# A change to a kernel

A Trainium2 kernel in raw Bass. Each change is traced through the code before it is run; then its result is given, and at the end why.

## The inputs

From the reference program:

~~~python
D_MODEL = 1024
BATCH = 1
SEQ = 256
DEPTH = 2
GRID_W = 64
MEM_LEN = 256
HEAD_DIM = 64
DA_HEADS = 4
DA_VDIM = 2 * HEAD_DIM
DA_QK = DA_HEADS * 2 * HEAD_DIM
DA_V = DA_HEADS * DA_VDIM
Q_BLOCK = 128
NA_HEADS = 8
NA_W = NA_HEADS * HEAD_DIM
NA_WIN_ROWS = 8
NA_WIN_COLS = 16
NA_QCOLS = 16
NA_KCOLS = 32
SC_W = 512
SC_K = 3
N_BRANCH = 3
BRANCH_W = 512
IN_SPLITS = (DA_QK, DA_QK, DA_V, NA_W, NA_W, NA_W, SC_W, SC_W, SC_W, N_BRANCH * D_MODEL)
IN_COLS = 7680
XA_HEADS = 4
XA_DIM = D_MODEL // XA_HEADS
D_FF = 2816
FFN_K = 3
ROPE_THETA = 10000.0
LN_EPS = 1e-5
D_MIX = D_MODEL
GLA_HEADS = 4
GLA_DK = 64
GLA_DV = 128
GLA_QK = GLA_HEADS * GLA_DK
GLA_WIDTH = GLA_HEADS * GLA_DV
GLA_LOWRANK = 16
GLA_TAU = 16.0
GLA_CHUNK = 64
SSD_HEADS = 8
SSD_HEADDIM = 64
SSD_WIDTH = SSD_HEADS * SSD_HEADDIM
SSD_GROUPS = 2
SSD_STATE = 64
SSD_BC = SSD_GROUPS * SSD_STATE
SSD_CONV = 4
SSD_CONV_DIM = SSD_WIDTH + 2 * SSD_BC
SSD_CHUNK = 128
D_FF_2 = 3584
N_EXPERTS = 8
TOP_K = 2
EPS = 1e-6
def setup_inputs(seed=0):
    out = dict(first_inputs(seed))
    for name, value in second_inputs(seed + 1).items():
        if name != "x":
            out[name + "_2"] = value
    return out
def setup_inputs(seed=0):
    import zlib
    import numpy as np
    out = dict(_drawn_inputs(seed))
    spreads = {}
    factors = {'lam_q1': 3.766,
     'lam_q2': 4.191,
     'lam_k2': 5.825,
     'subln_g': 8.0,
     'rpb': 8.0,
     'ffn_conv_b': 7.385,
     'norm1_w_2': 3.745,
     'gla_a_b_2': 5.076,
     'gla_norm_w_2': 8.0,
     'conv_b_2': 6.269,
     'ssd_norm_w_2': 26.762,
     'norm2_w_2': 3.473,
     'final_norm_w_2': 23.072,
     'd_skip_2': 30.057}
    for name, (base, spread) in spreads.items():
        noise = np.random.default_rng([zlib.crc32(name.encode()), seed]).standard_normal(out[name].shape)
        drawn = base * np.exp(spread * noise) if base else spread * noise
        out[name] = __import__('jax').numpy.asarray(drawn.astype(out[name].dtype))
    for name, factor in factors.items():
        out[name] = (out[name] * factor).astype(out[name].dtype)
    return out
~~~

## The kernel

This version passes the check below. Parts that the changes do not touch are left out, as marked.

~~~python
import math
from contextlib import ExitStack, contextmanager
import numpy as np
import concourse.bass as bass
from concourse import mybir
F32 = mybir.dt.float32
F32R = mybir.dt.float32r
ALU = mybir.AluOpType
ACT = mybir.ActivationFunctionType
AX = mybir.AxisListType
P = 128
TOK = 256
D = 1024
KD = D // P
# ... lines 15 to 17 left out
CH = 2048
CW = CH // KD
# ... lines 20 to 22 left out
ETILES = EC // P
# ... lines 24 to 33 left out
    def __init__(self, eng, own, given=()):
        self.eng, self.own, self.last = eng, own, own
        self.here, self.followed = {s.name: 1 for s in given}, set()
    def now(self, sem):
        return self.here.get(sem.name, 0)
    def bump(self, sem, by=1):
        self.followed.add(sem.name)
        self.here[sem.name] = self.here.get(sem.name, 0) + by
    def next(self, sem, by=1):
        self.bump(sem, by)
        return self.now(sem)
    def count(self, sem):
        self.last = sem if sem is not None else self.own
        self.bump(self.last)
        return self.last
# ... lines 49 to 58 left out
C_ID, C_ROT, C_COS, C_SIN, C_TRI, C_BAN, C_DIAG, C_WIN, C_HALF, C_EPS1, C_EPS2, C_ONE, C_IOTA = (
    0, 128, 256, 512, 768, 896, 1024, 1152, 1216, 1218, 1219, 1220, 1221)
C_ALL = C_IOTA + P
A_LNG, A_LNB, A_SUB, A_SCW, A_FF, A_LAM0, A_LAM1, A_LAMV = 0, 24, 48, 49, 61, 149, 150, 151
A_ALL = A_LAMV + 256
B_N1, B_N2, B_ADA, B_AB, B_GN, B_CW, B_CB, B_DTB, B_ALOG, B_DS, B_SN = 0, 8, 16, 64, 66, 67, 91, 97, 105, 113, 117
# ... lines 65 to 95 left out
def program(nc, io):
    w_in, w_branch, w_mix, xa_q, xa_kv, xa_o, ffn_in, ffn_out = (
        io[n] for n in ("w_in", "w_branch", "w_mix_out", "xa_q", "xa_kv", "xa_o", "ffn_w_in", "ffn_w_out"))
    with ExitStack() as ctx:
        def sb(name, *shape, dt=F32):
            return ctx.enter_context(nc.sbuf_tensor(name, [P, *shape], dt))
        def sem(name):
            return ctx.enter_context(nc.semaphore(name))
        def tiles(ap, k):
            return ap.rearrange("p (k t) -> p k t", k=k)
        def spread(ap, k):
            return ap.rearrange("p (o t) -> p o t", o=1).broadcast_to([P, k, ap.shape[1]])
        ring_head = sb("ring_head", 6, CH)
        xT = sb("xT", KD, TOK)
        work = sb("work", 2 * CH)
        yT = tiles(work[:, 0:CH], KD)
        merged = tiles(work[:, CH:2 * CH], KD)
        bias = work[:, 0:3072].rearrange("p (h j c) -> p h j c", h=8, j=6)
        memT = sb("memT", KD, TOK)
        kb = sb("kb", 4, TOK)
# ... lines 116 to 120 left out
        probs = sb("probs", 2, 512)
        const = sb("const", C_ALL)
        ones = sb("ones", P)
# ... lines 124 to 126 left out
        std = sb("std", TOK)
# ... lines 128 to 137 left out
        dta, route, second = (sb(n, 2, 8) for n in ("dta", "route", "second"))
        cumt = sb("cumt", 24)
# ... lines 140 to 148 left out
        with ExitStack() as loads:
            ring_tail = in_scope(loads, "ring_tail", SLOTS - 6, CH)
            with ExitStack() as mixer:
                qa, ka, qb, gb, gc, hc = (in_scope(mixer, n, 4, TOK) for n in ("qa", "ka", "qb", "gb", "gc", "hc"))
                va, vb = (in_scope(mixer, n, 2, 512) for n in ("va", "vb"))
                qhalf = [[in_scope(mixer, f"qhalf{a}{m}", 4, TOK) for m in range(2)] for a in range(2)]
# ... lines 155 to 164 left out
        ident = const[:, C_ID:C_ID + P]
        rot = const[:, C_ROT:C_ROT + P]
        tri = const[:, C_TRI:C_TRI + P]
        half = [const[:, C_HALF + m:C_HALF + m + 1] for m in range(2)]
        eps1, eps2, one = (const[:, c:c + 1] for c in (C_EPS1, C_EPS2, C_ONE))
        banks = ctx.enter_context(nc.psum_tensor("bank", [P, 8, 512], F32))
        bank = [banks[:, b, :] for b in range(8)]
        alr = scores[:, 1, 0:TOK]
        half_kv = probsT[:, :, :, :, :].rearrange("p a b c t -> p (a b c t)")
        qe = [tiles(half_kv[:, 512 * m:512 * m + 512], 2) for m in range(2)]
# ... lines 175 to 182 stand in the diff
        seg = flat[:, CH:2 * CH].rearrange("p (c h t) -> p c h t", c=2, h=8)
        xw = kb[:, 0:2, :].rearrange("p k t -> p (k t)")
        dtraw, dtabs, dt, aexp, wtail = (small[:, c:c + n] for c, n in ((0, 16), (16, 16), (32, 16), (48, 8), (56, 8)))
        logit, best, placef, pair = small[:, 0:16], small[:, 16:32], small[:, 32:48], small[:, 48:56]
        htok = work[:, CH:2 * CH].rearrange("p (t d) -> p t d", t=2)
        ye = memT[:, 4:8, :].rearrange("p k t -> p (k t)")
        select, weigh = (tiles(kb[:, i, :], 2) for i in range(2))
        esilu, eact = flat[:, 0:EC], flat[:, 1024:1024 + EC]
        both = tiles(banks[:, 6:8, :].rearrange("p b c -> p (b c)")[:, 0:EC], ETILES)
# ... lines 192 to 195 left out
        bank_full = [sem(f"bank_full{b}") for b in range(8)]
        bank_free = [sem(f"bank_free{b}") for b in range(8)]
        tensor_step, vector_step, scalar_step, pool_step = (sem(n + "_step") for n in ("tensor", "vector", "scalar", "pool"))
        inputs_in, mem_in, par_in, bias_in, par2_in = (sem(n) for n in ("inputs_in", "mem_in", "par_in", "bias_in", "par2_in"))
        windows_out = sem("windows_out")
        x_ready, y_ready, mean_ready, centred = sem("x_ready"), sem("y_ready"), sem("mean_ready"), sem("centred")
        x_pieces, y_pieces = sem("x_pieces"), sem("y_pieces")
# ... lines 203 to 207 left out
        heads_ready, merged_ready, lam_dot, lam_exp = sem("heads_ready"), sem("merged_ready"), sem("lam_dot"), sem("lam_exp")
# ... lines 209 to 219 left out
            "part_hi", "part_done", "gate_silu", "turn_ready", "turned", "eact_hi_ready", "eact_ready"))
        gather_full, gather_hi, gather_free = sem("gather_full"), sem("gather_hi"), sem("gather_free")
# ... lines 222 to 234 stand in the diff
            return (7 + 2 * c) % SLOTS
        def fills(u):
            return range(4 * (u // 3) + u % 3, 4 * (u // 3) + u % 3 + 1 + u % 3 // 2)
        def gate_rows(k):
            n, br = (k - 12) // 3, (0, 2, 1)[(k - 12) % 3]
# ... lines 240 to 246 stand in the diff
                with f.trip(per):
                    up(1, 2 * i + 1)
# ... lines 249 to 400 left out
        def _(pe):
            f = Follow(pe, tensor_step, free)
            turn, spent = [0], []
            def mm(out, lhsT, rhs, start, stop, done=None, **kw):
                ins = nc.tensor.matmul(out, lhsT, rhs, start=start, stop=stop, **kw)
                if done is not None:
                    ins.then_inc(f.count(done), 1)
                elif spent:
                    ins.then_inc(f.count(w_used[spent.pop()]), 1)
            def chunk(k=KD, n=CW, slot=None, pieces=1):
                s = turn[0] % SLOTS if slot is None else slot
                turn[0] += 1
                pe.wait_ge(w_loaded[s], f.next(w_loaded[s], 16 * pieces))
                return tiles(ring(s)[:, 0:k * n], k), s
            def open_bank(b):
                pe.wait_ge(bank_free[b], f.now(bank_free[b]))
                f.bump(bank_free[b])
            def piece(t, pieces, ready):
                if t == 6:
                    pe.wait_ge(ready, f.next(ready))
                elif t % 2 == 0:
                    pe.wait_ge(pieces, f.next(pieces))
            def by_features(b, x, w, k, done, normed=False):
# ... lines 424 to 430 stand in the diff
                w, s = chunk(k)
                open_bank(b)
                by_features(b, x, w, k, bank_full[b], normed)
                spent.append(s)
            def tokens(b, x):
                w, s = chunk()
                open_bank(b)
                for j in range(2):
                    for t in range(KD):
                        mm(bank[b][:, j * CW:(j + 1) * CW], x[:, t, j * P:(j + 1) * P], w[:, t, :],
                           t == 0, t == KD - 1, bank_full[b] if (j, t) == (1, KD - 1) else None)
                spent.append(s)
# ... lines 443 to 452 left out
            def taken(b):
                pe.wait_ge(bank_free[b], f.now(bank_free[b]))
# ... lines 455 to 533 left out
            for l in range(DEPTH):
                with f.trip(LAYER1):
# ... lines 536 to 650 left out
                    f.bump(x_ready)
                    ffn(FF1 // CW, FFN1_TRIP)
# ... lines 653 to 656 left out
            f.bump(x_ready)
            f.bump(x_pieces, 3)
# ... lines 659 to 684 stand in the diff
                    for j in range(4):
                        ins = nc.tensor.transpose(bank[2 + t][:, j * P:(j + 1) * P], qb[:, j, t * P:(t + 1) * P], ident)
                    ins.then_inc(f.count(bank_full[2 + t]), 1)
# ... lines 688 to 711 stand in the diff
                        h = 2 * j + m
                        for a in range(2):
                            at = m * TOK + a * P
                            mm(bank[j][:, at:at + P], va[:, a, h * P:(h + 1) * P], att[:, a, h, :], True, False,
                               skip_group_check=True)
                            for n in range(max(1, 2 * a), 2 * a + 2):
# ... lines 718 to 767 stand in the diff
                var_piece(3)
                spread_rstd()
                if l == 0:
                    ffn(FF2 // CW, FFN2_TRIP)
                else:
                    w, s = chunk(KD, 8)
                    open_bank(0)
# ... lines 775 to 781 left out
                    for q in range(4):
                        open_bank(4 + q)
                        for i in range(4):
                            ins = nc.tensor.transpose(bank[4 + q][:, i * P:(i + 1) * P],
# ... lines 786 to 885 left out
        def _(dve):
# ... lines 887 to 889 left out
            def pairs(b):
                return tiles(bank[b][:, :], 2)
            def take(b, dst, src=None):
                dve.wait_ge(bank_full[b], f.next(bank_full[b]))
                v.tensor_copy(dst, pairs(b) if src is None else src).then_inc(f.count(bank_free[b]), 1)
# ... lines 895 to 1095 left out
            def rms_gain(l, which, done=None):
                v.scalar_tensor_tensor(gain[:, :], mods[:, l, 24 * which + 8:24 * which + 16], 1.0,
                                       par2[l][:, 8 * which:8 * which + 8], ALU.add, ALU.mult).then_inc(f.count(done), 1)
            def add_gated(l, which, n, b, done):
                for i in range(2):
                    k = 2 * n + i
                    v.scalar_tensor_tensor(xT[:, k, :], pairs(b)[:, i, :], mods[:, l, 24 * which + 16 + k:24 * which + 17 + k],
                                           xT[:, k, :], ALU.mult, ALU.add).then_inc(f.count(done if i else vector_step), 1)
            dve.wait_ge(par2_in, f.next(par2_in, 80))
            for l in range(DEPTH):
                v.tensor_tensor(mods[:, l, :], mods[:, l, :], par2[l][:, B_ADA:B_ADA + 48], ALU.add).then_inc(f.count(vector_step), 1)
            for l in range(DEPTH):
                p2 = par2[l]
# ... lines 1109 to 1121 stand in the diff
                for tap in (3, 2, 1, 0):
                    s = 3 - tap
                    for j in range(6):
                        w = p2[:, B_CW + 6 * tap + j:B_CW + 6 * tap + j + 1]
                        if s == 0:
                            ins = v.tensor_scalar(dst[j], raw[j], w, p2[:, B_CB + j:B_CB + j + 1], ALU.mult, ALU.add)
                        else:
# ... lines 1129 to 1138 stand in the diff
                v.scalar_tensor_tensor(dt, dtraw, 0.0, dtabs, ALU.max, ALU.add).then_inc(f.count(vector_step), 1)
                dve.wait_ge(f.last, f.now(f.last))
                v.scalar_tensor_tensor(dta[:, :, :], tiles(dt, 2), -1.0, spread(aexp, 2), ALU.mult, ALU.mult).then_inc(f.count(dta_ready), 1)
                dve.wait_ge(decay_ln, f.next(decay_ln))
                v.scalar_tensor_tensor(z, z, 0.0, tiles(scores[:, 0, :], 2), ALU.min, ALU.subtract).then_inc(f.count(vector_step), 1)
# ... lines 1144 to 1146 left out
                run = probs[:, 0, :].rearrange("p (n c) -> p n c", c=64)
                zc = z.rearrange("p j (n c) -> p (j n) c", c=64)
                for n in range(8):
                    ins = v.tensor_tensor_scan(run[:, n, :], one.to_broadcast([P, 64]), zc[:, n, :], 0.0, ALU.mult, ALU.add)
                ins.then_inc(f.count(vector_step), 1)
# ... lines 1152 to 1157 stand in the diff
                v.scalar_tensor_tensor(qs, qa[:, 0:2, :], 0.125, grow2, ALU.mult, ALU.mult).then_inc(f.count(vector_step), 1)
                v.tensor_tensor(ke, qa[:, 2:4, :], shrink, ALU.mult).then_inc(f.count(vector_step), 1)
                dve.wait_ge(f.last, f.now(f.last))
                for m in range(2):
# ... lines 1162 to 1210 stand in the diff
                dve.wait_ge(bank_full[1], f.next(bank_full[1]))
                for c in range(2):
# ... lines 1213 to 1246 stand in the diff
                    if l == 0 and n in (1, 2):
                        split_low(n - 1, n - 1)
                rms_gain(l, 1)
                normed(xT, gain, mods[:, l, 24:32] if l == 0 else None)
                if l == 0:
                    dense(lambda p, i: f.bump(gate_full[p]), FF2 // CW, FFN2_TRIP)
                else:
                    take(0, tiles(logit, 2), tiles(bank[0][:, 0:16], 2))
# ... lines 1255 to 1261 left out
                    v.tensor_tensor(pair[:, 0:2], b2[:, :, 1], b2[:, :, 0], ALU.subtract).then_inc(f.count(route_in), 1)
# ... lines 1263 to 1369 left out
        def _(eng):
            f = Follow(eng, scalar_step, free)
            a = nc.scalar
            def take(b, dst, src=None):
                eng.wait_ge(bank_full[b], f.next(bank_full[b]))
                a.copy(dst, tiles(bank[b][:, :], 2) if src is None else src).then_inc(f.count(bank_free[b]), 1)
# ... lines 1376 to 1436 left out
            for _ in range(DEPTH):
                with f.trip(LAYER1):
# ... lines 1439 to 1483 left out
                    for k in range(KD):
                        ins = a.activation(xT[:, k, :], yT[:, k, :], ACT.Identity, bias=par[:, A_LNB + 8 + k:A_LNB + 9 + k])
                    ins.then_inc(f.count(x_ready), 1)
                    def silu_conv(p):
                        eng.wait_ge(conv_ready[p], f.next(conv_ready[p]))
                        a.activation(silu[:, p, :, :], conva[:, p, :, :], ACT.Silu).then_inc(f.count(silu_ready[p]), 1)
# ... lines 1490 to 1492 left out
            def silu_gate(p):
                a.activation(silu[:, p, :, :], tiles(bank[2 * p][:, :], 2), ACT.Silu).then_inc(f.count(silu_ready[p]), 1)
            f.bump(x_ready, -1)
            for l in range(DEPTH):
                if l == 0:
                    norm(eps2, xT, x_ready, False)
                else:
                    norm(eps2, xT, added, True, (0, 2))
                biased(yT, mods[:, l, 0:8], y_pieces, y_ready)
                eng.wait_ge(conv_in, f.next(conv_in))
# ... lines 1503 to 1537 stand in the diff
                if l == 0:
                    biased(x_hi, mods[:, l, 24:32], x_hi_ready, x_hi_ready)
                    dense(silu_gate, FF2 // CW, FFN2_TRIP)
                else:
                    biased(yT, mods[:, l, 24:32], y_pieces, y_ready)
                    eng.wait_ge(route_in, f.next(route_in))
                    a.activation(pair[:, 0:2], pair[:, 0:2], ACT.Exp).then_inc(f.count(pair_exp), 1)
                    for q in range(4):
                        take(4 + q, htok[:, q // 2, 512 * (q % 2):512 * (q % 2) + 512], bank[4 + q][:, :])
                    def high(c, done):
                        kind, step, i = PARTS[c]
                        n = 2 * EC if kind != "down" else D * (min(2 * i + 2, ETILES) - 2 * i)
                        if done > 0:
                            eng.wait_ge(part_done, done)
# ... lines 1552 to 1647 left out
        for at, value in ((B_N1, columns(np.asarray(i["norm1_w_2"])[l])), (B_N2, columns(np.asarray(i["norm2_w_2"])[l])),
                          (B_ADA, columns(np.asarray(i["ada_b_2"])[l])), (B_AB, columns(np.asarray(i["gla_a_b_2"])[l])),
                          (B_GN, columns(np.asarray(i["gla_norm_w_2"])[l])), (B_CW, columns(np.asarray(i["conv_w_2"])[l])),
                          (B_CB, columns(np.asarray(i["conv_b_2"])[l])), (B_DTB, rows(np.asarray(i["dt_bias_2"])[l])),
                          (B_ALOG, rows(np.asarray(i["a_log_2"])[l])),
                          (B_DS, columns(np.repeat(np.asarray(i["d_skip_2"])[l], 64))),
# ... lines 1654 to 1660 left out
def kernel(**inputs):
# ... lines 1662 to 1665 left out
    io = {n: nc.dram_tensor(f"in_{n}", a.shape, F32, kind="ExternalInput").ap() for n, a in arrays.items()}
    io["out"] = nc.dram_tensor("outT", (D, TOK), F32, kind="ExternalOutput").ap()
    io["windows"] = nc.dram_tensor("windows", (DEPTH, 64, 8, 7, 127), F32, kind="Internal").ap()
# ... lines 1669 to 1671 left out
~~~

## The check

Each version is built for the chip and then run in the instruction-level simulator with its race detector on. The run must end, and the outputs must be finite and agree with the reference within bounds. A version can fail by a data race, a semaphore race, a deadlock, NaN or inf, wrong values, a read of memory that it has not written, or a refusal by the build. The simulator fills memory that was never written with NaN and refuses most reads of bytes that still belong to an earlier tile. The race detector takes semaphore waits and drains, with what follows from them, as order. Queue order serves between TensorE's matmuls and transposes, except in the row-tile case below; on another engine it does not order a compute instruction's write after an earlier compute instruction's read, whatever the distance. It also counts as data races, when nothing orders them, two engines on one PSUM bank and 32-partition quadrant, reads included; two matmuls from different row tiles of one tiling mode into one bank and quadrant; and two Pool instructions in which different Q7 cores both read or both write the same 16 partitions, the cores being counted from each operand's start partition. A wait on an engine's compute instruction covers its earlier compute instructions. Most reads of SBUF or PSUM bytes last written under another tensor's name are refused, padding included.

## Change 1, to the kernel above

~~~diff
--- before.py
+++ after.py
@@ -175,8 +175,9 @@
         ke, ktail = (tiles(half_kv[:, c:c + 512], 2) for c in (1024, 1536))
         ktok = [hc[:, 2 * m:2 * m + 2, :] for m in range(2)]
         att = flat[:, 4096:5120].rearrange("p (a h t) -> p a h t", a=2, h=4)
-        states = work[:, 0:768].rearrange("p (n j v) -> p n j v", n=3, j=2)
-        cmg, btok, state = tiles(work[:, 768:1280], 2), work[:, 1280:1408], work[:, 1408:1920]
+        spare = [[qhalf[a][m][:, :, :].rearrange("p k t -> p (k t)") for m in range(2)] for a in range(2)]
+        states = spare[0][0][:, 0:768].rearrange("p (n j v) -> p n j v", n=3, j=2)
+        cmg, btok, state = tiles(spare[0][1][:, 0:512], 2), spare[0][1][:, 512:640], spare[1][0][:, 0:512]
         osq = memT[:, 4:8, :]
         cme = memT[:, 0:4, :].rearrange("p k t -> p (k t)").rearrange("p (h t) -> p h t", h=8)
         cumr, ecum = flat[:, 0:CH], flat[:, 5120:6144]
@@ -222,13 +223,14 @@
         ffn_summed, out_done = sem("ffn_summed"), sem("out_done")
         alr_ready, decay_in, decay_exp, decay_ln, cum_ready, cum_exp, gla_in = (sem(n) for n in (
             "alr_ready", "decay_in", "decay_exp", "decay_ln", "cum_ready", "cum_exp", "gla_in"))
-        normed_sq, normed_std = sem("normed_sq"), sem("normed_std")
+        normed_sq, normed_sum, normed_std, normed_inv, dt_in, gates_in = (sem(n) for n in (
+            "normed_sq", "normed_sum", "normed_std", "normed_inv", "dt_in", "gates_in"))
         conv_in, conv_silu, dt_ln, dta_ready, seg_ready, seg_exp, ssd_in, state_in = (sem(n) for n in (
             "conv_in", "conv_silu", "dt_ln", "dta_ready", "seg_ready", "seg_exp", "ssd_in", "state_in"))
         back_full, back_free, result_full, result_free, part_taken = (sem(n) for n in (
             "back_full", "back_free", "result_full", "result_free", "part_taken"))
-        proj_ready, pair_exp, pair_ready, route_in, chosen_ready, crowd_ready, select_ready, final_step = (sem(n) for n in (
-            "proj_ready", "pair_exp", "pair_ready", "route_in", "chosen_ready", "crowd_ready", "select_ready", "final_step"))
+        pair_exp, pair_ready, route_in, chosen_ready, crowd_ready, select_ready, final_step = (sem(n) for n in (
+            "pair_exp", "pair_ready", "route_in", "chosen_ready", "crowd_ready", "select_ready", "final_step"))
         free = w_used + bank_free + [result_free, down_done]
         block = ctx.enter_context(nc.Block())
         def ada_slot(c):
@@ -240,7 +242,7 @@
             return 8 * br + 2 * n
         def kpn(w):
             return w.rearrange("(k p) n -> p k n", p=P)
-        cuts = [[(1536, 16), (2832, 8)]] + [[(c, CW)] for c in (0, 256, 2064, 2320, 2576, 512, 768, 1024, 1280, 1552, 1808)]
+        cuts = [[(c, CW)] for c in (2064, 2320, 2576)] + [[(1536, 16), (2832, 8)]] + [[(c, CW)] for c in (0, 256, 512, 768, 1552, 1808, 1024, 1280)]
         def ffn_steps(up, down, n, engine, per, f):
             up(0, 0)
             for i in range((n - 1) // 2):
@@ -424,7 +426,7 @@
                 for j in range(2):
                     for t in range(k):
                         if normed and j == 0:
-                            piece(t, x_pieces, x_ready)
+                            piece(t, *((y_pieces, y_ready) if x is yT else (x_pieces, x_ready)))
                         mm(bank[b][:, j * TOK:(j + 1) * TOK], w[:, t, j * P:(j + 1) * P], x[:, t, :],
                            t == 0, t == k - 1, done if (j, t) == (1, k - 1) else None)
             def features(b, x, k=KD, normed=False):
@@ -659,26 +661,37 @@
             for l in range(DEPTH):
                 turn[0] = 0
                 norm_var((0, 2) if l else (4, 6))
+                for b in range(3):
+                    features(b, yT, normed=b == 0)
                 w, s = chunk(KD, 24, pieces=2)
                 open_bank(3)
                 for t in range(KD):
-                    piece(t, y_pieces, y_ready)
                     mm(bank[3][0:16, 0:TOK], w[:, t, 0:16], yT[:, t, :], t == 0, t == KD - 1)
                 for j in range(2):
                     for t in range(KD):
                         mm(bank[3][:, TOK + 8 * j:TOK + 8 * j + 8], yT[:, t, j * P:(j + 1) * P], w[:, t, 16:24],
                            t == 0, t == KD - 1, bank_full[3] if (j, t) == (1, KD - 1) else None)
                 spent.append(s)
-                for b in (0, 1, 2, 3, 0):
+                for b in range(2):
                     features(b, yT)
-                open_bank(1)
+                taken(3)
+                open_bank(2)
                 for j in range(2):
-                    mm(bank[1][:, j * TOK:(j + 1) * TOK], kb[0:16, 2 + l, j * P:(j + 1) * P], alr[0:16, :], True, True,
-                       bank_full[1] if j else None)
-                for b in (2, 3):
-                    tokens(b, yT)
-                for b in range(4):
-                    features(b, yT)
+                    mm(bank[2][:, j * TOK:(j + 1) * TOK], kb[0:16, 2 + l, j * P:(j + 1) * P], alr[0:16, :], True, True,
+                       bank_full[2] if j else None)
+                tokens(6, yT)
+                pe.wait_ge(dta_ready, f.next(dta_ready))
+                open_bank(5)
+                for c in range(2):
+                    mm(bank[5][:, 8 * c:8 * c + 8], tri, dta[:, c, :], True, True)
+                mm(bank[5][:, 16:24], ones[:, :], dta[:, 0, :], True, True, bank_full[5])
+                for q in range(4):
+                    open_bank(q)
+                    for i in range(4):
+                        c, h = q // 2, 4 * (q % 2) + i
+                        mm(bank[q][:, i * P:(i + 1) * P], dta[:, c, h:h + 1].to_broadcast([P, P]), tri, True, True,
+                           bank_full[q] if i == 3 else None)
+                tokens(7, yT)
                 pe.wait_ge(conv_silu, f.next(conv_silu))
                 for t in range(2):
                     open_bank(2 + t)
@@ -688,24 +701,37 @@
                 open_bank(1)
                 nc.tensor.transpose(bank[1][:, 0:P], ka[:, 0, 0:P], ident).then_inc(f.count(bank_full[1]), 1)
                 pe.wait_ge(gla_in, f.next(gla_in))
-                open_bank(1)
+                open_bank(0)
                 for t in range(2):
                     for j in range(2):
-                        ins = nc.tensor.transpose(bank[1][:, (2 * t + j) * P:(2 * t + j + 1) * P], ktail[:, j, t * P:(t + 1) * P], ident)
-                ins.then_inc(f.count(bank_full[1]), 1)
+                        ins = nc.tensor.transpose(bank[0][:, (2 * t + j) * P:(2 * t + j + 1) * P], ktail[:, j, t * P:(t + 1) * P], ident)
+                ins.then_inc(f.count(bank_full[0]), 1)
                 for a in range(2):
                     open_bank(2 + a)
                     for h in range(4):
                         mm(bank[2 + a][:, h * P:(h + 1) * P], ke[:, h // 2, a * P:(a + 1) * P],
                            qe[h % 2][:, h // 2, a * P:(a + 1) * P], True, True, bank_full[2 + a] if h == 3 else None)
-                taken(1)
+                pe.wait_ge(ssd_in, f.next(ssd_in))
+                open_bank(1)
+                for c in range(2):
+                    for g in range(2):
+                        mm(bank[1][:, (2 * c + g) * P:(2 * c + g + 1) * P], ka[:, 0, c * P:(c + 1) * P], cmg[:, g, c * P:(c + 1) * P],
+                           True, True, bank_full[1] if (c, g) == (1, 1) else None)
+                features(6, yT)
+                taken(0)
+                taken(7)
                 for j in range(2):
-                    open_bank(j)
+                    open_bank(4 + j)
                     for n in range(3):
                         for m in range(2):
                             h = 2 * j + m
-                            mm(bank[j][64 * m:64 * m + 64, n * P:(n + 1) * P], ktok[n % 2][:, n // 2, h * 64:h * 64 + 64],
-                               va[:, n // 2, h * P:(h + 1) * P], True, True, bank_full[j] if (n, m) == (2, 1) else None)
+                            mm(bank[4 + j][64 * m:64 * m + 64, n * P:(n + 1) * P], ktok[n % 2][:, n // 2, h * 64:h * 64 + 64],
+                               va[:, n // 2, h * P:(h + 1) * P], True, True, bank_full[4 + j] if (n, m) == (2, 1) else None)
+                pe.wait_ge(state_in, f.next(state_in))
+                open_bank(2)
+                mm(bank[2][:, :], btok, xw, True, True, bank_full[2])
+                features(7, yT)
+                taken(5)
                 for j in range(2):
                     open_bank(j)
                     for m in range(2):
@@ -718,50 +744,61 @@
                                 at = m * TOK + n * 64
                                 mm(bank[j][:, at:at + 64], states[:, n - 1, j, :], qe[m][:, j, n * 64:n * 64 + 64],
                                    False, n == 2 * a + 1, bank_full[j] if (m, n) == (1, 3) else None, skip_group_check=True)
-                pe.wait_ge(normed_sq, f.next(normed_sq))
-                for j in range(2):
-                    open_bank(4 + j)
-                    for m in range(2):
-                        mm(bank[4 + j][:, m * TOK:(m + 1) * TOK], ones[:, :], osq[:, 2 * j + m, :], True, True,
-                           bank_full[4 + j] if m else None)
-                pe.wait_ge(dta_ready, f.next(dta_ready))
-                for q in range(4):
-                    open_bank(q)
-                    for i in range(4):
-                        c, h = q // 2, 4 * (q % 2) + i
-                        mm(bank[q][:, i * P:(i + 1) * P], dta[:, c, h:h + 1].to_broadcast([P, P]), tri, True, True,
-                           bank_full[q] if i == 3 else None)
-                open_bank(0)
-                for c in range(2):
-                    mm(bank[0][:, 8 * c:8 * c + 8], tri, dta[:, c, :], True, True)
-                mm(bank[0][:, 16:24], ones[:, :], dta[:, 0, :], True, True, bank_full[0])
-                pe.wait_ge(ssd_in, f.next(ssd_in))
-                open_bank(1)
-                for c in range(2):
-                    for g in range(2):
-                        mm(bank[1][:, (2 * c + g) * P:(2 * c + g + 1) * P], ka[:, 0, c * P:(c + 1) * P], cmg[:, g, c * P:(c + 1) * P],
-                           True, True, bank_full[1] if (c, g) == (1, 1) else None)
-                pe.wait_ge(state_in, f.next(state_in))
-                open_bank(2)
-                mm(bank[2][:, :], btok, xw, True, True, bank_full[2])
                 pe.wait_ge(pair_ready, f.next(pair_ready))
                 for j in range(2):
-                    open_bank(j)
+                    open_bank(2 + j)
                     for i in range(2):
                         for m in range(2):
                             h = 4 * j + 2 * i + m
                             for c in range(2):
-                                out = bank[j][64 * m:64 * m + 64, i * TOK + c * P:i * TOK + (c + 1) * P]
+                                out = bank[2 + j][64 * m:64 * m + 64, i * TOK + c * P:i * TOK + (c + 1) * P]
                                 mm(out, vb[:, c, h * 64:h * 64 + 64], seg[:, c, h, :], True, c == 0, skip_group_check=True)
                             mm(out, state[:, h * 64:h * 64 + 64], cme[:, h, :], False, True,
-                               bank_full[j] if (i, m) == (1, 1) else None, skip_group_check=True)
+                               bank_full[2 + j] if (i, m) == (1, 1) else None, skip_group_check=True)
+                features(6, yT)
                 pe.wait_ge(normed_sq, f.next(normed_sq))
-                open_bank(4)
-                for j in range(4):
-                    mm(bank[4][:, 0:TOK], ones[:, :], hc[:, j, :], j == 0, j == 3, bank_full[4] if j == 3 else None)
+                for h in range(4):
+                    for t in range(2):
+                        mm(bank[4][:, 2 * h + t:2 * h + t + 1], osq[:, h, t * P:(t + 1) * P], ones[:, 0:1], True, True,
+                           normed_sum if (h, t) == (3, 1) else None)
+                pe.wait_ge(normed_sq, f.next(normed_sq))
+                taken(2)
+                for t in range(2):
+                    for j in range(4):
+                        mm(bank[2][:, t:t + 1], hc[:, j, t * P:(t + 1) * P], ones[:, 0:1], j == 0, j == 3,
+                           normed_sum if (j, t) == (3, 1) else None)
+                pe.wait_ge(normed_inv, f.next(normed_inv))
+                for j in range(2):
+                    open_bank(4 + j)
+                    for i in range(4):
+                        mm(bank[4 + j][:, i * P:(i + 1) * P], std[:, 16 + 4 * j + i:17 + 4 * j + i].to_broadcast([P, P]), ident, True, True,
+                           bank_full[4 + j] if i == 3 else None)
+                pe.wait_ge(normed_inv, f.next(normed_inv))
+                open_bank(3)
+                for t in range(2):
+                    mm(bank[3][:, t * P:(t + 1) * P], std[:, 24 + t:25 + t].to_broadcast([P, P]), ident, True, True,
+                       bank_full[3] if t else None)
+                features(7, yT)
+                def half_out(n, w, tops, begin, done=None):
+                    for t in tops:
+                        for j in range(2):
+                            last = done is not None and (t, j) == (tops[-1], 1)
+                            mm(bank[n][:, j * TOK:(j + 1) * TOK], w[:, t, j * P:(j + 1) * P], merged[:, t, :],
+                               begin and (t, j) == (tops[0], 0), done is not None and t == tops[-1], done if last else None,
+                               skip_group_check=True)
+                pe.wait_ge(merged_ready, f.next(merged_ready))
+                outs = []
+                for n in range(2):
+                    outs.append(chunk())
+                    open_bank(n)
+                    half_out(n, outs[n][0], range(4, 8), True)
                 pe.wait_ge(merged_ready, f.next(merged_ready))
                 for n in range(4):
-                    features(n, merged)
+                    if n < 2:
+                        half_out(n, outs[n][0], range(4), False, bank_full[n])
+                        spent.append(outs[n][1])
+                    else:
+                        features(n, merged)
                     f.bump(bank_free[n], -1)
                     if n:
                         var_piece(n - 1)
@@ -1109,13 +1146,8 @@
                 dve.wait_ge(f.last, f.now(f.last))
                 rms_gain(l, 0)
                 normed(xT, gain)
-                dve.wait_ge(bank_full[3], f.next(bank_full[3]))
-                v.tensor_tensor(tiles(dtraw, 2), tiles(bank[3][:, TOK:TOK + 16], 2), spread(p2[:, B_DTB:B_DTB + 8], 2), ALU.add).then_inc(f.count(vector_step), 1)
-                dve.wait_ge(f.last, f.now(f.last))
-                v.scalar_tensor_tensor(dtabs, dtraw, -1.0, dtraw, ALU.mult, ALU.max).then_inc(f.count(vector_step), 1)
-                v.tensor_copy(alr[0:16, :], bank[3][0:16, 0:TOK]).then_inc(f.count(bank_free[3]), 1)
-                for c, dst in enumerate([qa[:, 0:2, :], qa[:, 2:4, :], hc[:, 0:2, :], hc[:, 2:4, :], kb[:, 0:2, :]]):
-                    take(c % 4, dst)
+                for c, dst in enumerate([hc[:, 0:2, :], hc[:, 2:4, :], kb[:, 0:2, :]]):
+                    take(c, dst)
                 dve.wait_ge(f.last, f.now(f.last))
                 raw = [hc[:, j, :] for j in range(4)] + [kb[:, j, :] for j in range(2)]
                 dst = [qb[:, j, :] for j in range(4)] + [ka[:, j, :] for j in range(2)]
@@ -1129,10 +1161,17 @@
                             ins = v.scalar_tensor_tensor(dst[j][:, s:TOK], raw[j][:, 0:TOK - s], w, dst[j][:, s:TOK], ALU.mult, ALU.add)
                     ins.then_inc(f.count(conv_in if tap == 0 else vector_step), 1)
                     dve.wait_ge(f.last, f.now(f.last))
-                dve.wait_ge(bank_full[1], f.next(bank_full[1]))
+                dve.wait_ge(bank_full[3], f.next(bank_full[3]))
+                v.tensor_tensor(tiles(dtraw, 2), tiles(bank[3][:, TOK:TOK + 16], 2), spread(p2[:, B_DTB:B_DTB + 8], 2), ALU.add).then_inc(f.count(vector_step), 1)
+                dve.wait_ge(f.last, f.now(f.last))
+                v.scalar_tensor_tensor(dtabs, dtraw, -1.0, dtraw, ALU.mult, ALU.max).then_inc(f.count(dt_in), 1)
+                v.tensor_copy(alr[0:16, :], bank[3][0:16, 0:TOK]).then_inc(f.count(bank_free[3]), 1)
+                for c in range(2):
+                    take(c, qa[:, 2 * c:2 * c + 2, :])
+                dve.wait_ge(bank_full[2], f.next(bank_full[2]))
                 z = ka[:, 2:4, :]
                 for j in range(2):
-                    v.tensor_scalar(z[:, j, :], pairs(1)[:, j, :], p2[:, B_AB + j:B_AB + j + 1], None, ALU.add).then_inc(f.count(bank_free[1] if j else vector_step), 1)
+                    v.tensor_scalar(z[:, j, :], pairs(2)[:, j, :], p2[:, B_AB + j:B_AB + j + 1], None, ALU.add).then_inc(f.count(bank_free[2] if j else vector_step), 1)
                 dve.wait_ge(f.last, f.now(f.last))
                 v.scalar_tensor_tensor(tiles(scores[:, 0, :], 2), z, -1.0, z, ALU.mult, ALU.max).then_inc(f.count(decay_in), 1)
                 dve.wait_ge(dt_ln, f.next(dt_ln))
@@ -1152,6 +1191,26 @@
                 dve.wait_ge(f.last, f.now(f.last))
                 v.tensor_tensor(scores[:, 1, :].rearrange("p (n c) -> p n c", c=64), run[:, :, 63:64].broadcast_to([P, 8, 64]), run,
                                 ALU.subtract).then_inc(f.count(cum_ready), 1)
+                dve.wait_ge(conv_silu, f.next(conv_silu))
+                for g in range(2):
+                    v.tensor_scalar(cmg[:, g, :], ka[:, 1, :], half[g], None, ALU.mult).then_inc(f.count(ssd_in if g else vector_step), 1)
+                v.memset(att, 0.0).then_inc(f.count(vector_step), 1)
+                take(5, cumt[:, :], bank[5][:, 0:24])
+                dve.wait_ge(f.last, f.now(f.last))
+                v.scalar_tensor_tensor(wtail, cumt[:, 16:24], float(D), cumt[:, 0:8], ALU.mult, ALU.subtract).then_inc(f.count(vector_step), 1)
+                for q in range(4):
+                    if q < 2:
+                        dve.wait_ge(bank_full[q], f.next(bank_full[q]))
+                        cum = bank[q]
+                    else:
+                        cum = cumr[:, q * 512:(q + 1) * 512]
+                        take(q, cum, bank[q][:, :])
+                        dve.wait_ge(f.last, f.now(f.last))
+                    for i in range(4):
+                        c, h = q // 2, 4 * (q % 2) + i
+                        v.scalar_tensor_tensor(seg[:, c, h, :], cum[:, i * P:(i + 1) * P], cumt[:, 8 * c + h:8 * c + h + 1],
+                                               const[:, C_BAN:C_BAN + P], ALU.subtract, ALU.add).then_inc(
+                                                   f.count(seg_ready if (q, i) == (3, 3) else bank_free[q] if q < 2 and i == 3 else vector_step), 1)
                 dve.wait_ge(cum_exp, f.next(cum_exp))
                 grow2, shrink, tail = tiles(probs[:, 1, :], 2), tiles(scores[:, 0, :], 2), tiles(scores[:, 1, :], 2)
                 qs = tiles(probs[:, 0, :], 2)
@@ -1162,49 +1221,17 @@
                     v.tensor_scalar(qe[m], qs, half[m], None, ALU.mult).then_inc(f.count(vector_step), 1)
                 v.tensor_tensor(ktail, qa[:, 2:4, :], tail, ALU.mult).then_inc(f.count(gla_in), 1)
                 for t in range(2):
-                    take(2 + t, va[:, :, t * CW:(t + 1) * CW])
-                for c, dst in enumerate([gb[:, 0:2, :], gb[:, 2:4, :], gc[:, 0:2, :], gc[:, 2:4, :]]):
-                    take(c, dst)
-                v.memset(att, 0.0).then_inc(f.count(proj_ready), 1)
-                for t in range(2):
                     dve.wait_ge(bank_full[2 + t], f.next(bank_full[2 + t]))
                     v.tensor_tensor(tiles(vb[:, t, :], 8), tiles(bank[2 + t][:, :], 8),
                                     dt[:, 8 * t:8 * t + 8].rearrange("p (h o) -> p h o", o=1).broadcast_to([P, 8, 64]), ALU.mult).then_inc(f.count(bank_free[2 + t]), 1)
                 take(1, btok, bank[1][:, 0:P])
-                dve.wait_ge(bank_full[1], f.next(bank_full[1]))
+                dve.wait_ge(bank_full[0], f.next(bank_full[0]))
                 for m in range(2):
-                    v.tensor_scalar(ktok[m], pairs(1), half[m], None, ALU.mult).then_inc(f.count(bank_free[1] if m else vector_step), 1)
+                    v.tensor_scalar(ktok[m], pairs(0), half[m], None, ALU.mult).then_inc(f.count(bank_free[0] if m else vector_step), 1)
                 allow = const[:, C_DIAG:C_DIAG + P].bitcast(mybir.dt.uint32)
                 for a in range(2):
                     dve.wait_ge(bank_full[2 + a], f.next(bank_full[2 + a]))
                     v.copy_predicated(att[:, a, :, :], spread(allow, 4), tiles(bank[2 + a][:, :], 4)).then_inc(f.count(bank_free[2 + a]), 1)
-                for j in range(2):
-                    dve.wait_ge(bank_full[j], f.next(bank_full[j]))
-                    for n in range(3):
-                        new = bank[j][:, n * P:(n + 1) * P]
-                        if n == 0:
-                            ins = v.tensor_copy(states[:, 0, j, :], new)
-                        else:
-                            at = j * TOK + n * 64 + 63
-                            ins = v.scalar_tensor_tensor(states[:, n, j, :], states[:, n - 1, j, :], probs[:, 1, at:at + 1], new, ALU.mult, ALU.add)
-                        ins.then_inc(f.count(bank_free[j] if n == 2 else vector_step), 1)
-                        dve.wait_ge(f.last, f.now(f.last))
-                for j in range(2):
-                    take(j, merged[:, 2 * j:2 * j + 2, :])
-                dve.wait_ge(f.last, f.now(f.last))
-                v.tensor_tensor(osq, merged[:, 0:4, :], merged[:, 0:4, :], ALU.mult).then_inc(f.count(normed_sq), 1)
-                for q in range(4):
-                    take(q, cumr[:, q * 512:(q + 1) * 512], bank[q][:, :])
-                take(0, cumt[:, :], bank[0][:, 0:24])
-                dve.wait_ge(f.last, f.now(f.last))
-                for c in range(2):
-                    for h in range(8):
-                        at = (8 * c + h) * P
-                        v.scalar_tensor_tensor(seg[:, c, h, :], cumr[:, at:at + P], cumt[:, 8 * c + h:8 * c + h + 1],
-                                               const[:, C_BAN:C_BAN + P], ALU.subtract, ALU.add).then_inc(f.count(vector_step), 1)
-                v.scalar_tensor_tensor(wtail, cumt[:, 16:24], float(D), cumt[:, 0:8], ALU.mult, ALU.subtract).then_inc(f.count(seg_ready), 1)
-                for g in range(2):
-                    v.tensor_scalar(cmg[:, g, :], ka[:, 1, :], half[g], None, ALU.mult).then_inc(f.count(ssd_in if g else vector_step), 1)
                 dve.wait_ge(seg_exp, f.next(seg_exp))
                 v.tensor_tensor(tiles(xw, 8), tiles(vb[:, 0, :], 8), wtail.rearrange("p (h o) -> p h o", o=1).broadcast_to([P, 8, 64]),
                                 ALU.mult).then_inc(f.count(state_in), 1)
@@ -1213,34 +1240,55 @@
                     for g in range(2):
                         s = seg[:, c, 4 * g:4 * g + 4, :]
                         v.tensor_tensor(s, s, spread(bank[1][:, (2 * c + g) * P:(2 * c + g + 1) * P], 4), ALU.mult).then_inc(f.count(bank_free[1] if (c, g) == (1, 1) else vector_step), 1)
+                def grown(g, done):
+                    v.tensor_tensor(cme[:, 4 * g:4 * g + 4, :], tiles(ecum, 8)[:, 4 * g:4 * g + 4, :], spread(cmg[:, g, P:TOK], 4),
+                                    ALU.mult).then_inc(f.count(done), 1)
+                grown(0, vector_step)
+                for j in range(2):
+                    dve.wait_ge(bank_full[4 + j], f.next(bank_full[4 + j]))
+                    for n in range(3):
+                        new = bank[4 + j][:, n * P:(n + 1) * P]
+                        if n == 0:
+                            ins = v.tensor_copy(states[:, 0, j, :], new)
+                        else:
+                            at = j * TOK + n * 64 + 63
+                            ins = v.scalar_tensor_tensor(states[:, n, j, :], states[:, n - 1, j, :], probs[:, 1, at:at + 1], new, ALU.mult, ALU.add)
+                        ins.then_inc(f.count(bank_free[4 + j] if n == 2 else vector_step), 1)
+                        dve.wait_ge(f.last, f.now(f.last))
                 take(2, state, bank[2][:, :])
-                for g in range(2):
-                    v.tensor_tensor(cme[:, 4 * g:4 * g + 4, :], tiles(ecum, 8)[:, 4 * g:4 * g + 4, :], spread(cmg[:, g, P:TOK], 4),
-                                    ALU.mult).then_inc(f.count(pair_ready if g else vector_step), 1)
-                dve.wait_ge(normed_std, f.next(normed_std))
-                v.reciprocal(osq[:, 0:2, :], osq[:, 0:2, :]).then_inc(f.count(vector_step), 1)
+                grown(1, pair_ready)
                 for j in range(2):
-                    dve.wait_ge(bank_full[j], f.next(bank_full[j]))
+                    take(j, merged[:, 2 * j:2 * j + 2, :])
+                dve.wait_ge(f.last, f.now(f.last))
+                v.tensor_tensor(osq, merged[:, 0:4, :], merged[:, 0:4, :], ALU.mult).then_inc(f.count(normed_sq), 1)
+                for j in range(2):
+                    dve.wait_ge(bank_full[2 + j], f.next(bank_full[2 + j]))
                     for i in range(2):
                         t = 2 * j + i
-                        v.scalar_tensor_tensor(merged[:, 4 + t, :], qb[:, t, :], p2[:, B_DS + t:B_DS + t + 1], pairs(j)[:, i, :],
-                                               ALU.mult, ALU.add).then_inc(f.count(bank_free[j] if i else vector_step), 1)
+                        v.scalar_tensor_tensor(merged[:, 4 + t, :], qb[:, t, :], p2[:, B_DS + t:B_DS + t + 1], pairs(2 + j)[:, i, :],
+                                               ALU.mult, ALU.add).then_inc(f.count(bank_free[2 + j] if i else vector_step), 1)
                 dve.wait_ge(f.last, f.now(f.last))
+                dve.wait_ge(gates_in, f.next(gates_in))
                 v.tensor_tensor(merged[:, 4:8, :], merged[:, 4:8, :], gc[:, :, :], ALU.mult).then_inc(f.count(vector_step), 1)
                 dve.wait_ge(f.last, f.now(f.last))
                 v.tensor_tensor(hc[:, :, :], merged[:, 4:8, :], merged[:, 4:8, :], ALU.mult).then_inc(f.count(normed_sq), 1)
-                v.reciprocal(osq[:, 2:4, :], osq[:, 2:4, :]).then_inc(f.count(vector_step), 1)
-                dve.wait_ge(f.last, f.now(f.last))
-                v.scalar_tensor_tensor(merged[:, 0:4, :], merged[:, 0:4, :], p2[:, B_GN:B_GN + 1], osq, ALU.mult, ALU.mult).then_inc(f.count(vector_step), 1)
-                dve.wait_ge(f.last, f.now(f.last))
-                v.tensor_tensor(merged[:, 0:4, :], merged[:, 0:4, :], gb[:, :, :], ALU.mult).then_inc(f.count(vector_step), 1)
-                dve.wait_ge(normed_std, f.next(normed_std))
-                v.reciprocal(std[:, :], std[:, :]).then_inc(f.count(vector_step), 1)
-                dve.wait_ge(f.last, f.now(f.last))
+                for at, n in ((4, 8), (12, 2)):
+                    dve.wait_ge(normed_std, f.next(normed_std))
+                    v.reciprocal(std[:, at + 12:at + 12 + n], std[:, at:at + n]).then_inc(f.count(normed_inv), 1)
+                for j in range(2):
+                    dve.wait_ge(bank_full[4 + j], f.next(bank_full[4 + j]))
+                    v.scalar_tensor_tensor(merged[:, 2 * j:2 * j + 2, :], merged[:, 2 * j:2 * j + 2, :], p2[:, B_GN:B_GN + 1], pairs(4 + j),
+                                           ALU.mult, ALU.mult).then_inc(f.count(bank_free[4 + j]), 1)
+                dve.wait_ge(bank_full[3], f.next(bank_full[3]))
                 for j in range(4):
-                    ins = v.scalar_tensor_tensor(merged[:, 4 + j, :], merged[:, 4 + j, :], p2[:, B_SN + j:B_SN + j + 1], std[:, :],
+                    ins = v.scalar_tensor_tensor(merged[:, 4 + j, :], merged[:, 4 + j, :], p2[:, B_SN + j:B_SN + j + 1], bank[3][:, 0:TOK],
                                                  ALU.mult, ALU.mult)
                 ins.then_inc(f.count(merged_ready), 1)
+                dve.wait_ge(f.last, f.now(f.last))
+                for j in range(2):
+                    dve.wait_ge(gates_in, f.next(gates_in))
+                    m = merged[:, 2 * j:2 * j + 2, :]
+                    v.tensor_tensor(m, m, gb[:, 2 * j:2 * j + 2, :], ALU.mult).then_inc(f.count(merged_ready if j else bank_free[3]), 1)
                 for n in range(4):
                     dve.wait_ge(bank_full[n], f.next(bank_full[n]))
                     add_gated(l, 0, n, n, added)
@@ -1503,35 +1551,46 @@
                 a.activation(qb[:, :, :], qb[:, :, :], ACT.Silu).then_inc(f.count(scalar_step), 1)
                 a.activation(ka[:, 0:2, :], ka[:, 0:2, :], ACT.Silu).then_inc(f.count(conv_silu), 1)
                 a.activation(aexp, par2[l][:, B_ALOG:B_ALOG + 8], ACT.Exp).then_inc(f.count(scalar_step), 1)
+                for b, n in ((4, 2), (5, 3)):
+                    f.bump(bank_full[b], n)
+                    f.bump(bank_free[b], n)
+                eng.wait_ge(dt_in, f.next(dt_in))
                 a.activation(dtabs, dtabs, ACT.Exp, scale=-1.0).then_inc(f.count(scalar_step), 1)
                 eng.wait_ge(decay_in, f.next(decay_in))
                 a.activation(scores[:, 0, :], scores[:, 0, :], ACT.Exp, scale=-1.0).then_inc(f.count(scalar_step), 1)
                 eng.wait_ge(f.last, f.now(f.last))
                 a.activation(dtabs, dtabs, ACT.Ln, bias=one).then_inc(f.count(dt_ln), 1)
                 a.activation(scores[:, 0, :], scores[:, 0, :], ACT.Ln, bias=one).then_inc(f.count(decay_ln), 1)
+                a.preload_act_table(ACT.Exp)
+                take(6, va[:, :, 0:CW])
                 eng.wait_ge(cum_ready, f.next(cum_ready))
                 a.activation(probs[:, 1, :], probs[:, 0, :], ACT.Exp).then_inc(f.count(scalar_step), 1)
                 a.activation(scores[:, 0, :], probs[:, 0, :], ACT.Exp, scale=-1.0).then_inc(f.count(scalar_step), 1)
                 a.activation(scores[:, 1, :], scores[:, 1, :], ACT.Exp).then_inc(f.count(cum_exp), 1)
-                a.preload_act_table(ACT.Silu)
-                eng.wait_ge(proj_ready, f.next(proj_ready))
-                a.activation(gb[:, :, :], gb[:, :, :], ACT.Silu).then_inc(f.count(scalar_step), 1)
-                a.activation(gc[:, :, :], gc[:, :, :], ACT.Silu).then_inc(f.count(scalar_step), 1)
-                a.preload_act_table(ACT.Sqrt)
-                for j in range(2):
-                    take(4 + j, osq[:, 2 * j:2 * j + 2, :])
-                eng.wait_ge(f.last, f.now(f.last))
-                a.activation(osq, osq, ACT.Sqrt, bias=eps2, scale=float(D // P)).then_inc(f.count(normed_std), 1)
                 eng.wait_ge(seg_ready, f.next(seg_ready))
                 a.activation(flat[:, CH:2 * CH], flat[:, CH:2 * CH], ACT.Exp).then_inc(f.count(scalar_step), 1)
                 a.activation(ecum, cumr[:, 1024:2048], ACT.Exp).then_inc(f.count(scalar_step), 1)
                 a.activation(wtail, wtail, ACT.Exp).then_inc(f.count(seg_exp), 1)
+                take(7, va[:, :, CW:2 * CW])
+                take(6, gc[:, 0:2, :])
+                take(7, gc[:, 2:4, :])
+                eng.wait_ge(f.last, f.now(f.last))
+                a.preload_act_table(ACT.Silu)
+                a.activation(gc[:, :, :], gc[:, :, :], ACT.Silu).then_inc(f.count(gates_in), 1)
+                take(6, gb[:, 0:2, :])
+                eng.wait_ge(f.last, f.now(f.last))
+                a.activation(gb[:, 0:2, :], gb[:, 0:2, :], ACT.Silu).then_inc(f.count(gates_in), 1)
                 a.preload_act_table(ACT.Sqrt)
-                take(4, std[:, :], bank[4][:, 0:TOK])
+                eng.wait_ge(normed_sum, f.next(normed_sum))
+                a.activation(std[:, 4:12], bank[4][:, 0:8], ACT.Sqrt, bias=eps2, scale=1.0 * D // P).then_inc(f.count(normed_std), 1)
+                eng.wait_ge(normed_sum, f.next(normed_sum))
+                a.activation(std[:, 12:14], bank[2][:, 0:2], ACT.Sqrt, bias=eps2, scale=2.0).then_inc(f.count(normed_std), 1)
+                a.preload_act_table(ACT.Silu)
+                take(7, gb[:, 2:4, :])
                 eng.wait_ge(f.last, f.now(f.last))
-                a.activation(std[:, :], std[:, :], ACT.Sqrt, bias=eps2, scale=2.0).then_inc(f.count(normed_std), 1)
+                a.activation(gb[:, 2:4, :], gb[:, 2:4, :], ACT.Silu).then_inc(f.count(gates_in), 1)
                 if l == 0:
-                    eng.wait_ge(merged_ready, f.now(merged_ready) + 1)
+                    eng.wait_ge(merged_ready, f.now(merged_ready) + 2)
                     split_high(0, 0)
                     split_high(1, 1)
                 norm(eps2, xT, added)
~~~

### Trace

1. Hunks in order.
 - Views: `states`, `cmg`, `btok`, `state` move from `work[:, 0:1920]` into `qhalf`.
 - Semaphores: `normed_sum`, `normed_inv`, `dt_in`, `gates_in` are added and `proj_ready` is dropped.
 - `cuts` is reordered. `by_features` chooses `y_pieces`/`y_ready` when `x is yT`.
 - PE: new order, banks 4 to 7 used, one-column sums, broadcast matmuls, `half_out`.
 - DVE: convolution first, seg before GLA, states from banks 4/5, two `merged_ready` increments.
 - ACT: `va`, `gb`, `gc` taken from banks 6/7, counter bumps, `merged_ready` plus 2.

2. Weights. PE consumes three features into `hc`, `hc`, `kb` (2064, 2320, 2576), then the 24-column chunk with `pieces=2`, then two features into `qa` (0, 256), tokens 6/7 into `va` (512, 768), features 6/7 into `gc` (1552, 1808), and features 6/7 into `gb` (1024, 1280). The new `cuts` list has exactly this order. The loader lines are left out; the number of chunks remains 12.

3. Do `w_used` increments get lost? `spent` is popped by the next `mm` without `done`. tokens(6) is popped by the first bank 5 matmul, tokens(7) by the first att matmul, the first features(6) by a state matmul, the first features(7) by a GLA output, the second features(6) by the first osq sum, and the second features(7) by `half_out`. Each has a receiver after its last read.

4. Views. `qhalf[a][m]` has 4*256 = 1024 elements. `states` needs 768, `cmg` plus `btok` 640, and `state` 512. All fit. Each is written before it is read: `cmg` for both g, `states` n = 0, 1, 2, `btok` and `state` by `take`. `yT` is work[0:2048] and must now live until the last `features(7, yT)`; the old `states` would have overwritten it, and the move removes that. The next ACT norm waits on `added`, which follows that matmul. An overlay of the mixer space by FFN buffers is not printed; `split_high` waits for both `merged_ready` increments, behind every qhalf read.

5. First features on bank 0 while the norm may still use its banks (0, 2) at l = 1? PE begins after the first `y_pieces`. The norm bodies are left out. DVE's `normed(xT, gain)` gets no bank argument for either l, whereas PE and ACT do. Banks 1 and 2 open only after `y_ready` in features(0). The printed lines show no reader of bank 0 at that time, but cannot fully close this.

6. Counters. Bank 4 fills per layer: states, broadcast = 2. Bank 5: cumt, states, broadcast = 3. ACT bumps (4, 2), (5, 3), so its later `take(4 + q)` agrees. Banks 6 and 7 fill three times, and ACT takes va, gc, gb from each: three. DVE's own 4/5 counts are 2 and 3. How DVE uses 6/7 in the FFN is left out.

7. Early phase. DVE takes banks 0 to 2, convolves, then reads bank 3. PE's small matmul and q/k features wait for takes 0 and 1, which precede the convolution. `taken(3)` covers alr. `alr` sits in scores[:, 1], overwritten only after DVE's wait for `bank_full[2]`. `dt_in` orders dtabs before ACT's Exp. `dta_ready` is incremented before DVE waits `decay_ln`.

8. Seg phase. PE fills bank 5, then 0 to 3, each with `open_bank`. DVE reads banks 0/1 directly: one PSUM input, `const` from SBUF, legal. For q = 2, 3 it copies to cumr[1024:2048] and waits `f.last`. ACT's `ecum` reads only that half. Banks 0/1 are freed at i = 3. `seg_ready` sits on (3, 3) and, DVE completing in order, covers `wtail`.

9. Deadlock? ACT reaches `take(7, va)` after `seg_ready`; DVE gives that from banks 0 to 3 and 5, which PE fills before tokens(7). PE's `taken(7)` needs ACT's take, with `seg_ready` already given. PE's `features(6)` needs ACT's va take, earlier still. DVE's wait for bank 4 needs `taken(0)`, from ktok issued earlier. `state_in` is issued before DVE waits bank 4. `taken(5)` needs only the states. DVE's first `gates_in` needs gc from banks 6/7, filled before the state-pair phase. No cycle.

10. GLA data. `va` is written by ACT; `taken(7)` covers the earlier take from 6. `taken(0)` covers both ktok writes. `btok` precedes `state_in` on DVE. `taken(5)` covers `states` for both j, and att. `pair_ready` follows `take(2, state)` and grown(0). `ke`, `qe` follow `gla_in`. qs overwrites probs[:, 0] after `cum_exp`, which covers ACT's and DVE's reads.

11. Bank 4 sums lack `open_bank`. The last reader was DVE's state loop; `taken(5)` covers it by DVE order. ACT reads columns 0:8 after `normed_sum`; PE rewrites bank 4 only after `normed_inv`, itself behind `normed_std`. Bank 2 sums come after `taken(2)`; ACT's read is followed by the second `normed_inv`, before `features(2, merged)`.

12. Values. Column 2h+t holds head h, token half t. The reciprocals go to std 16:24 and 24:26. Bank 4+j block i reads 16+4j+i, head 2j+i//2, half i%2, matching `pairs(4 + j)`. With ident as rhs, output column n gets std[n]. Scales are 8.0 and 2.0 as before, on the same `ones`. The shapes of the one-column sums are K = 128, M = 128, N = 1.

13. DVE write after read: osq reads merged[0:4], later scaled in place. The wait for `bank_full[4]` follows PE's `normed_sq` wait. The hc square reads merged[4:8]; the `bank_full[3]` wait follows the second `normed_sq`. The gb product follows a wait on `f.last`. `hc` is rewritten after PE's ktok reads, proved by `bank_full[4]` and `[5]`.

14. `half_out`: start only at (4, 0). The Trainium skill's PSUM page says first_mm clears the bits of the whole bank for the written quadrants, so (4, 1) without start overwrites its own columns. Later t = 5..7 and t = 0..3 accumulate. No other matmul enters banks 0/1 between halves. Stops fall on t = 3 for both j, and `bank_full` on the last. The -1 bump still matches one open per bank.

15. Gates: increments gc = 1, gb low = 2, gb high = 3; DVE waits 1, 2, 3. ACT's last take from 7 is filled by PE's `features(7)` before `merged_ready`. `merged_ready` goes up twice per layer, PE waits twice, and ACT waits now+2. ACT's in-place Silus wait on their takes. `bank_free[3]` is released after the wait covering all four bank 3 reads.

16. Forecast: no fault in the printed lines. The riskiest new access is the unopened bank 4 sum, closed by `taken(5)` and the `normed_inv` wait. The remaining doubt is the unseen norm's use of banks 0/2 in step 5 and the unseen FFN counters. A pass is expected.

Verdict before the run: it passes the check (chance of passing: 77 in 100).

### Result

The version passed the check. It also gave the right result on a Trainium2 chip.

## Why change 1 passed

A near version failed with a data race:

~~~text
PsumBankConflict: PSUM bank conflict (core 0): Activation READ(bank) and the earlier PE WRITE(bank) both use PSUM bank 4, partitions 0-31, and nothing orders them: the earlier instruction is PE instruction #8548 and engine Activation is only synchronized with PE instructions through #8544.
Prior Instruction I-12208 :  PE Matmult out=[dt.float32@bank_set+2432:[[4096, 128], [1, 128]]] in=[dt.float32@const_set:[[1349, 128], [1, 128]], dt.float32@work_set+768:[[4096, 128], [1, 128]]] start_tensor_calc=True stop_tensor_calc=True is_transpose=True tile_size=(128, 128) tile_position=(0, 0)  update:S[bank_full4]++1
[cut]
~~~

From that version to this one:

~~~diff
--- before.py
+++ after.py
@@ -1552,4 +1552,7 @@
                 a.activation(ka[:, 0:2, :], ka[:, 0:2, :], ACT.Silu).then_inc(f.count(conv_silu), 1)
                 a.activation(aexp, par2[l][:, B_ALOG:B_ALOG + 8], ACT.Exp).then_inc(f.count(scalar_step), 1)
+                for b, n in ((4, 2), (5, 3)):
+                    f.bump(bank_full[b], n)
+                    f.bump(bank_free[b], n)
                 eng.wait_ge(dt_in, f.next(dt_in))
                 a.activation(dtabs, dtabs, ACT.Exp, scale=-1.0).then_inc(f.count(scalar_step), 1)
~~~

The easiest place to break is ACT's own count of the banks. `take` waits for `f.next(bank_full[b])`, a value that ACT's `Follow` keeps for itself.

In the old kernel ACT itself took bank 4 twice a layer (`take(4 + j, ...)`, `take(4, std[:, :], ...)`) and bank 5 once, so its count kept up. Now DVE takes those banks: per layer `bank_full[4]` rises twice (states, broadcast) and `bank_full[5]` three times (cumt, states, broadcast). The lines `for b, n in ((4, 2), (5, 3))` with `f.bump(bank_full[b], n)` add exactly that.

Without them ACT's count before `take(4 + q, htok...)` at l = 1 is 4 short on bank 4 and 6 short on bank 5, so the wait is met by old increments. The message shows this. The PE write at offset 2432 = 4 * 512 + 384 is the i = 3 transpose into bank 4, with source `work_set+768` (`yT`, k = 3). It is #8548 and updates `bank_full4`, while ACT is synchronized only through #8544. The ACT reader is likely that `take`, since the message gives it no id.

The deciding rule, from the check and the PSUM page, is that two engines on one bank and quadrant need an order. The counts come from the code.

The trace in hindsight. The forecast was right. Step 6 decided it: it recounted 2 and 3 fills and tied the bumps to the later `take(4 + q)`. Step 16 ranked the unopened bank 4 sum as riskiest instead, while the near version broke at the counter.

Step 7 is inexact in "PE's small matmul and q/k features wait for takes 0 and 1". Of these, only the q/k features open banks 0 and 1. The alr matmul waits for `taken(3)`, given after the convolution, and for bank 2. The 24-column chunk opens bank 3.

Step 5 is false in "whereas PE and ACT do": ACT's l = 0 call, `norm(eps2, xT, x_ready, False)`, has no bank argument.

Step 5's bank doubt and step 6's FFN counters rested on left-out lines; the pass settles both for the checker.

To carry over. When a PSUM bank's consumer moves to another engine and semaphore targets are kept as per-engine counts, recount the fills per layer for each engine that waits on that bank later, and check that its count is advanced by the fills it no longer takes.
